# A change to a kernel

A Trainium2 kernel in Tile. Each change is traced through the code before it is run; then its result is given, and at the end why.

## The inputs

From the reference program:

~~~python
D_MODEL = 1024
BATCH = 1
SEQ = 512
DEPTH = 1
N_META = 16
D_FF = 2816
RET_HEADS = 4
RET_DK = 256
RET_DV = 512
RET_CHUNK = 128
ATT_HEADS = 8
ATT_DH = 128
IDX_HEADS = 8
IDX_DH = 64
TOPK_MAX = 256
DSA_QBLOCK = 32
ROPE_THETA = 10000.0
EPS = 1e-6
RET_QK = RET_HEADS * RET_DK
RET_V = RET_HEADS * RET_DV
ATT_W = ATT_HEADS * ATT_DH
IDX_Q = IDX_HEADS * IDX_DH
IN_SPLITS = (RET_QK, RET_QK, RET_V, RET_V, ATT_W, ATT_W, ATT_W, IDX_Q, IDX_DH, IDX_HEADS, D_MODEL, D_MODEL)
D_IN = sum(IN_SPLITS)
kernel_name = 'hybrid_retention_dsa_macaron'
_drawn_inputs = setup_inputs
def setup_inputs(seed: int = 0) -> dict:
    key = jax.random.key(seed)
    ks = jax.random.split(key, 16)
    f32 = jnp.float32
    def dense(k, fan_in, fan_out):
        return jax.random.normal(k, (DEPTH, fan_in, fan_out), f32) * fan_in ** -0.5
    def gain(k, shape):
        return 1.0 + 0.02 * jax.random.normal(k, shape, f32)
    return {
        'x': jax.random.normal(ks[0], (BATCH, SEQ, D_MODEL), f32),
        'meta_tokens': jax.random.normal(ks[1], (N_META, D_MODEL), f32),
        'ffn1_norm': gain(ks[2], (DEPTH, D_MODEL)),
        'ffn1_w_gate': dense(ks[3], D_MODEL, D_FF),
        'ffn1_w_up': dense(ks[4], D_MODEL, D_FF),
        'ffn1_w_down': dense(ks[5], D_FF, D_MODEL),
        'mix_norm': gain(ks[6], (DEPTH, D_MODEL)),
        'w_in': dense(ks[7], D_MODEL, D_IN),
        'w_ret_out': dense(ks[8], RET_V, D_MODEL),
        'w_att_out': dense(ks[9], ATT_W, D_MODEL),
        'w_mix_out': dense(ks[10], D_MODEL, D_MODEL),
        'ffn2_norm': gain(ks[11], (DEPTH, D_MODEL)),
        'ffn2_w_gate': dense(ks[12], D_MODEL, D_FF),
        'ffn2_w_up': dense(ks[13], D_MODEL, D_FF),
        'ffn2_w_down': dense(ks[14], D_FF, D_MODEL),
        'final_norm': gain(ks[15], (D_MODEL,)),
    }
def setup_inputs(seed=0):
    import zlib
    import numpy as np
    out = dict(_drawn_inputs(seed))
    spreads = {}
    factors = {'ffn1_norm': 5.001, 'mix_norm': 3.563, 'ffn2_norm': 7.467, 'final_norm': 2.86}
    for name, (base, spread) in spreads.items():
        noise = np.random.default_rng([zlib.crc32(name.encode()), seed]).standard_normal(out[name].shape)
        drawn = base * np.exp(spread * noise) if base else spread * noise
        out[name] = __import__('jax').numpy.asarray(drawn.astype(out[name].dtype))
    for name, factor in factors.items():
        out[name] = (out[name] * factor).astype(out[name].dtype)
    return out
~~~

## The kernel

This version passes the check below. Parts that the changes do not touch are left out, as marked.

~~~python
import math
from contextlib import ExitStack
import numpy as np
import concourse.bass as bass
import concourse.tile as tile
from concourse import mybir
from concourse.masks import make_identity
from concourse._compat import with_exitstack
F32 = mybir.dt.float32
F32R = mybir.dt.float32r
AF = mybir.ActivationFunctionType
ALU = mybir.AluOpType
PSUM = bass.MemoryType.PSUM
DRAM = bass.MemoryType.DRAM
P = 128
D = 1024
KD = D // P
S = 512
NM = 16
T = S + NM
TX = 576
WPAD = 64
# ... lines 23 to 40 left out
KQ = [0, 112, 240, 256, 496]
UB = 240
# ... lines 43 to 68 left out
def kernel_body(ctx: ExitStack, tc: tile.TileContext, x, meta, g1, wg1, wu1, wd1, gm,
# ... lines 70 to 77 left out
    def pool(name, bufs=1, space=None, side=None):
# ... lines 79 to 81 left out
        return tc.tile_pool(name=name, bufs=bufs, reuse_waits="tile", **kw)
    cpool = ctx.enter_context(tc.tile_pool(name="cpool", bufs=1))
    xpool = ctx.enter_context(tc.tile_pool(name="xpool", bufs=1))
    wpool = ctx.enter_context(tc.tile_pool(name="wpool", bufs=2))
    dpool = ctx.enter_context(tc.tile_pool(name="dpool", bufs=1, space=DRAM))
# ... lines 87 to 95 left out
    def split(src, hi, lo, eng=nc.vector):
        nc.scalar.activation(hi, src, AF.Copy)
        eng.tensor_tensor(lo, src, hi.bitcast(F32), ALU.subtract)
    def split_gain(src, gain, hi, lo):
        ins = nc.scalar.activation(hi, src, AF.Identity, scale=gain)
        nc.vector.scalar_tensor_tensor(lo, src, gain, hi.bitcast(F32), ALU.mult, ALU.subtract)
        return ins
    w_at = [8]
    def load_w(src, nk, n):
        raw = wpool.tile([P, 2048], F32, tag="raw", name="raw", bufs=2)
# ... lines 106 to 108 left out
    def split_w(v, eng=nc.vector):
        nk, n = v.shape[1], v.shape[2]
        hi = wpool.tile([P, 1024 + WPAD], F32R, tag="whi", name="whi", bufs=3)[:, w_at[0] :]
        lo = wpool.tile([P, 1024 + WPAD], F32R, tag="wlo", name="wlo", bufs=3)[:, w_at[0] :]
        hv = hi[:, : nk * n].rearrange("p (k c) -> p k c", k=nk)
        lv = lo[:, : nk * n].rearrange("p (k c) -> p k c", k=nk)
        split(v, hv, lv, eng)
        return hv, lv
    def mm3(outs, w, xs, nk, first=True, last=True, onto=False, between=()):
        wh, wl = w
        for k in range(nk):
# ... lines 120 to 123 left out
            for i, (a, b) in enumerate(((wh, xh), (wh, xl), (wl, xh))):
                for o, sl in outs:
                    nc.tensor.matmul(o, a[:, k, :], b[:, sl], start=first and k == 0 and i == 0,
# ... lines 127 to 143 left out
    def new_x(k, at=0):
# ... lines 145 to 157 left out
    def tmp():
        if tp.get("make"):
            return tp["make"]()
        return tp["pool"].tile([P, T], F32, tag="tmp", name="tmp", bufs=tp["bufs"])
    def folded(ssum, f, t, n=S):
# ... lines 163 to 165 left out
        nc.vector.tensor_tensor(ssum[up, :n], ssum[up, :n], t[up], ALU.add)
# ... lines 167 to 180 left out
    def rstd_of(col, n, dim, dst, sp, psum, tail, apart=False):
        nb = -(-n // P)
        ms = sp.tile([P, 5], F32, tag="ms", name="ms", bufs=2)
        nc.vector.tensor_scalar(ms[:, :nb], col[:, :nb], 1.0 / dim, EPS, ALU.mult, ALU.add)
# ... lines 185 to 216 left out
    def add_square(h, ssum, first, tpool, n=T, bufs=2, eng=nc.gpsimd):
        if first:
            nc.scalar.activation(ssum[:, :n], h, AF.Square)
        else:
            sq = tpool.tile([P, wide(n)], F32, tag="sq", name="sq", bufs=bufs)
            nc.scalar.activation(sq[:, :n], h, AF.Square)
            eng.tensor_tensor(ssum[:, :n], ssum[:, :n], sq[:, :n], ALU.add)
# ... lines 224 to 238 left out
    nc.gpsimd.memset(xlast, 0.0)
    def new_ident2(p):
        tp["ident2"] = p.tile([P, P // 2], F32, tag="ident2", name="ident2")
        nc.gpsimd.tensor_tensor(tp["ident2"], ident[:, : P // 2], ident[:, P // 2 :], ALU.add)
    def in_two(src, hi, lo):
# ... lines 244 to 280 stand in the diff
        def __init__(self, n, width, wg, wu):
            self.n, self.th, self.width, self.wg, self.wu = n, n // 2, width, wg, wu
            self.one, self.two = slice(0, n // 2), slice(n // 2, n)
            self.hid, self.xn, self.ts, self.behind = {}, [], {}, []
        def wsum(self):
            return self.sums.tile([P, 4 * self.n], F32, tag="wsum", name="wsum", bufs=2)
        def room(self, name):
            return self.rooms.tile([P, 4, self.th], F32, tag=name, name=name, bufs=2)
# ... lines 289 to 297 left out
        def hidden(self, f, src, which=(0, 1)):
# ... lines 299 to 305 left out
            return in_two(src, *(hid[f, 2] if len(which) == 2 else hid[f + which[0]]))
        def spare(self, c, name):
            return self.hidp.tile([P, 2, self.width], F32, tag=f"h{c}2", name=name)[:, :, : self.n]
        def gate_of(self, src, t, norm):
            nc.vector.tensor_tensor(t, src, norm, ALU.mult)
            nc.scalar.activation(t, t, AF.Silu)
            nc.vector.tensor_tensor(t, t, norm, ALU.mult)
            return t
# ... lines 314 to 318 left out
        def new_scaled(self):
            self.xn.append(self.wsum().rearrange("p (k t) -> p k t", k=4))
# ... lines 321 to 325 left out
        def add_t(self, n, a, b):
            self.ts[n] = self.room(("g", "st")[n % 2 == 0])
            nc.vector.tensor_tensor(self.ts[n], a, b, ALU.subtract)
        def split_t(self, n):
            split(self.ts[n], *self.tsum(n))
# ... lines 331 to 333 left out
        def moving(self, name):
# ... lines 335 to 337 left out
            k0, sl = {"B11": (0, self.one), "B21": (4, self.one), "B22": (4, self.two)}[name]
            return lambda k: tuple(t[:, sl] for t in xs(k + k0))
# ... lines 340 to 343 left out
        def seven(self, src_w, f, take, soon=False):
            d, th = {}, self.th
            c1, c2 = slice(0, P), slice(P, 2 * P)
            def product(ps, w, j, name, first):
                mm3([(ps[:, :th], slice(0, th))], [t[:, j : j + 4, :] for t in w], self.moving(name), 4, first, True, not first)
            def copy(name, ps):
                d[name] = self.rooms.tile([P, th], F32, tag=name, name=name, bufs=2)
                nc.scalar.activation(d[name], ps[:, :th], AF.Copy)
            def pre1():
                d["raw"] = load_w(src_w[:, f * P : (f + 2) * P], KD, 2 * P)
            def pre2():
                raw = d["raw"]
                s = d["s"] = self.wsum()[:, : 16 * P].rearrange("p (a k c) -> p a k c", a=4, k=4)
                nc.vector.tensor_tensor(s[:, 1], raw[:, :4, c2], raw[:, 4:, c2], ALU.add)
# ... lines 358 to 362 left out
            def run1(w, lower):
                d["X"], d["Z"], d["Y"] = (self.bank(f"psq{c}") for c in "XZY")
                product(d["X"], w, 0, "B11", True)
                copy("p1", d["X"])
                lower()
                product(d["Z"], w, 4, "B21", True)
                take(0, d["Z"], d["p1"])
                self.catch_up()
            def run2(w, lower):
                product(d["X"], w, 0, "T2", False)
                copy("u2", d["X"])
                lower()
                product(d["Y"], w, 4, "T1", True)
                copy("p5", d["Y"])
            def run3(w, lower):
                product(d["X"], w, 0, "T3", False)
                take(3, d["X"], d["p5"])
                lower()
                self.next_sum4()
                product(d["Y"], w, 4, "B22", False)
                take(1, d["Y"], d["u2"])
            def run4(w, lower):
                product(d["X"], w, 0, "T4", False)
                if not soon:
                    lower()
                take(2, d["X"], None)
# ... lines 389 to 394 left out
        def pair_steps(self, f, soon):
            d, th = {}, self.th
            def take_gate(i, ps, other):
                if i == 0:
                    d["g"], d["st"] = self.room("g"), self.room("st")
                g, st = d["g"], d["st"]
                if other is not None:
                    nc.vector.tensor_tensor(g[:, i], ps[:, :th], other, ALU.add)
# ... lines 403 to 408 left out
            def take_up(i, ps, other):
                if i == 0:
                    d["u"] = self.room("g")
                u, st = d["u"], d["st"]
                tiles = u.rearrange("p (a b) t -> p a (b t)", a=2)
                if other is not None:
                    nc.vector.tensor_tensor(u[:, i], ps[:, :th], other, ALU.add)
# ... lines 416 to 437 left out
    if True:
# ... lines 439 to 465 left out
        half = (slice(0, D // 2), slice(D // 2, D))
        xt = [st_pool.tile([n, D], F32, tag=f"xt{b}", name=f"xt{b}") for b, (_, n) in enumerate(bounds)]
# ... lines 468 to 477 left out
        first_raw = [wpool.tile([P, 2048], F32, tag="raw", name="raw", bufs=2)[:, : KD * P]
                     .rearrange("p (k c) -> p k c", k=KD) for _ in range(2)]
        lo, hi = slice(0, 4), slice(4, 8)
        for cs, ks in zip(half, (lo, hi)):
# ... lines 482 to 485 left out
        for b in range(2, 5):
            load_x(b, slice(0, D))
# ... lines 488 to 514 left out
        def new_w():
            return [wpool.tile([P, 1024 + WPAD], F32R, tag=n, name=n, bufs=3)[:, w_at[0] : w_at[0] + 1024]
                    .rearrange("p (k c) -> p k c", k=KD) for n in ("whi", "wlo")]
# ... lines 518 to 533 left out
        junk = st_pool.tile([P, D], F32, tag="junk", name="junk")
        with tc.manual_schedule(engines={mybir.EngineType.PE, mybir.EngineType.Activation, mybir.EngineType.DVE}):
# ... lines 536 to 544 left out
            first = [turned(0, (0, 2)), turned(0, (1, 3))]
            taken(first[0], 0)
            taken(first[1], 0)
            weights(0, lo)
# ... lines 549 to 551 left out
            first += [turned(0, (4, 6)), turned(0, (5, 7))]
            gate_part(0, 0, (0, 1), (2,))
            taken(first[0], 1)
            taken(first[1], 1)
            gate_part(0, 0, (2,))
            gate_part(0, 0, (3,))
            weights(0, hi)
            keep_busy(2)
            taken(first[2], 0)
            taken(first[3], 0)
# ... lines 562 to 564 left out
            kept(first[0], True)
            for k in range(6):
                gate_part(1, 0, (k,), (0, 1))
            taken(first[2], 1)
            taken(first[3], 1)
            kept(first[1], True)
# ... lines 571 to 575 left out
            kept(first[2], False)
            taken(second[0], 0)
            kept(second[0], False)
            kept(first[3], True)
# ... lines 580 to 612 left out
            norm = rstd_of(sums, T, D, R, fp, lambda: psr, 0)
# ... lines 614 to 633 left out
        with tc.manual_schedule(engines=BUSY):
# ... lines 635 to 648 left out
            ts = s1.spare("h", "t")
# ... lines 650 to 667 left out
            ts = s1.spare("h", "t")
# ... lines 669 to 679 left out
        def down(f0, nf, taken_by):
            raws = {}
            steps = []
            for c in range(KD):
# ... lines 684 to 688 left out
                def run(w, lower, c=c):
# ... lines 690 to 707 left out
        steps = down(0, 4, keep_sums)
# ... lines 709 to 717 left out
        first, second = slice(0, 2 * P), slice(2 * P, 4 * P)
# ... lines 719 to 728 left out
        def room(name):
# ... lines 730 to 736 left out
        loads = {0: 2, 2: 2, 4: 1, 5: 2, 7: 2}
# ... lines 738 to 755 left out
        ts = {}
# ... lines 757 to 767 left out
        def early_step(i):
# ... lines 769 to 773 left out
            def run(w, lower):
# ... lines 775 to 858 left out
        class Values:
# ... lines 860 to 909 left out
            def steps(self, nxt, beside):
# ... lines 911 to 913 left out
                def step(i):
# ... lines 915 to 919 left out
                    def run(w, lower):
# ... lines 921 to 925 left out
                            d["Z"] = [sm_tile("psvZ") for _ in range(2)]
# ... lines 927 to 942 left out
                                nc.vector.tensor_tensor(r, d["Z"][t].rearrange("p (c d) -> p c d", c=4), r, ALU.add)
# ... lines 944 to 960 left out
        def gate_step(c0, i):
# ... lines 962 to 964 left out
            def run(w, lower):
# ... lines 966 to 978 left out
        pipe = steps_through(steps)
# ... lines 980 to 1017 left out
    w_at[0] = 0
# ... lines 1019 to 1024 left out
    def rope_swap(ps, cos, sin, half, n, eng=nc.gpsimd):
        a, b = tmp(), tmp()
        av, bv = a[:, :n], b[:, :n]
        for r in range(0, P, 2 * half):
            lo, hi = slice(r, r + half), slice(r + half, r + 2 * half)
# ... lines 1030 to 1080 left out
    def split_values(raw, parts, apart=False):
        src, (hi, lo) = raw[:, 2:4], (p[:, 2:4, :] for p in parts)
        split(raw[:, :2], *(p[:, :2, :] for p in parts))
        nc.scalar.activation(hi, src, AF.Copy)
        late = lambda: nc.vector.tensor_tensor(lo, src, hi.bitcast(F32), ALU.subtract)
# ... lines 1086 to 1097 left out
        at = [32 * i for i in range(1, 3) if order[i] == "h"][0]
        nc.scalar.activation(t[at : at + NM], src, AF.Copy)
        at = 32 * order.index("l")
# ... lines 1101 to 1118 left out
    if True:
# ... lines 1120 to 1130 left out
            heads[0]["raw"] = [rt.tile([P, S], F32, tag="to", name="vraw", bufs=4) for _ in range(4)]
# ... lines 1132 to 1142 left out
        def index_queries(i):
            late = slice(P, S)
# ... lines 1145 to 1206 left out
        def decayed(h):
# ... lines 1208 to 1210 left out
            for kb in range(5):
# ... lines 1212 to 1220 left out
                u0 = UB + NM + KQ[kb] - kb * P
# ... lines 1222 to 1244 left out
            t = rt.tile([P, S], F32, tag="to", name="to", bufs=4)
# ... lines 1246 to 1289 left out
        def tiles(key, src, c0, n, nk=KD, width=P):
# ... lines 1291 to 1301 left out
        def pair():
            next(picks["pairs"], None)
        def proj(name, sl, between, behind):
            def run(w, lower):
# ... lines 1306 to 1317 left out
        def gates_of(h):
# ... lines 1319 to 1348 left out
                    picks["steps"] = select_steps()
# ... lines 1350 to 1365 left out
            if h == 0:
                run0 = runs[0]
                def first(w, lower):
# ... lines 1369 to 1380 left out
        def queries_keys(h):
# ... lines 1382 to 1400 left out
            def k0(ps):
# ... lines 1402 to 1414 left out
            inside = ((2, pair), (4, pair), (6, pair)) if h == 1 else ()
            return (steps_of(tiles(("rq", h), w_in, OFF_RQ + h * DK, 2), [proj("psrq", REAL, ((5, pair),) if h == 1 else (), q0), proj("psrq", REAL, (), q1)])
                    + steps_of(tiles(("rk", h), w_in, OFF_RK + h * DK, 2), [proj("psrk", None, (), k0), proj("psrk", None, inside, k1)]))
        def outputs(h, beside):
            def step(i):
                def run(w, lower):
                    if h == 0 and i == 0:
                        ixs.close()
                        ap = mx["acc"] = accs.enter_context(pool("acc", 1, side="right"))
                        acc_r.extend(ap.tile([P, S], F32, tag=f"accr{c}", name=f"accr{c}") for c in range(KD))
# ... lines 1425 to 1435 left out
                    for j in range(2):
# ... lines 1437 to 1445 left out
                        else:
                            TT(a, ps, a, ALU.add)
# ... lines 1448 to 1450 left out
                return run
# ... lines 1452 to 1488 left out
        with tc.manual_schedule(engines=BUSY):
            for _ in range(4):
                next(pipe)
# ... lines 1492 to 1518 left out
        with tc.manual_schedule(engines=BUSY):
            for _ in pipe:
# ... lines 1521 to 1523 left out
        raw = vr["raw"]
# ... lines 1525 to 1542 left out
    with pool("ao") as ao:
        vo = [ao.tile([P, AH, S], F32R, tag=f"vo{i}", name="vo") for i in range(2)]
        ao_parts = [(vo[0][:, c, :], vo[1][:, c, :]) for c in range(AH)]
        with pool("at") as at:
# ... lines 1547 to 1556 left out
            land = [at.tile([P, S - q0], F32, tag=f"land{kb}", name=f"land{kb}") for kb, q0 in enumerate(Q0)]
            land.append(at.tile([NM, NM], F32, tag="land4", name="land4"))
# ... lines 1559 to 1584 left out
            def score(j, q, k):
# ... lines 1586 to 1598 left out
                nc.vector.tensor_tensor_reduce(s[:, :n], sv, bias[j], 1.0, MARK, ALU.add,
# ... lines 1600 to 1612 left out
            def turn(h):
                for j in (2, 1, 0, 3):
                    m = min(-(-(NM + P * (j + 1)) // 32), 16)
                    nc.vector.transpose(cross[:, :m, j, :], prob[j][:, : 32 * m].rearrange("p (b k) -> p b k", k=32))
                nc.vector.transpose(crosst, prob[3][:, S : S + 32])
                d = pd[h % 2]
                for a in range(4):
                    nc.gpsimd.dma_start(d.rearrange("(b i) a c -> a i b c", i=32)[a],
                                        cross[32 * a : 32 * a + 32].rearrange("p b j c -> p b (j c)"))
                nc.gpsimd.dma_start(land[4], crosst[96 : 96 + NM, NM:])
            def turned(h):
                for kb, q0 in enumerate(Q0):
                    nc.sync.dma_start(land[kb].rearrange("p (a c) -> p a c", a=4),
                                      pd[h % 2, kb * P : (kb + 1) * P, :, q0 // 4 :])
            def turned_parts():
                parts = []
                for kb, q0 in enumerate(Q0):
                    ph, pl = part_tiles(kb, S - q0)
                    split(land[kb], ph, pl)
                    parts.append((ph, pl))
                split_rows(land[4], tp["p"][:, :NM], "hlh")
                return parts
            def weigh_turned(h, parts, v):
# ... lines 1636 to 1645 left out
                split(*(t.rearrange(f"p ({o}) -> p a j c", a=4, j=4) for o, t in zip(("a j c", "j a c", "j a c"), (ps, *ao_parts[h]))))
# ... lines 1647 to 1688 left out
            for h in range(AH):
# ... lines 1690 to 1709 left out
                if h == 1:
                    vrs.close()
                    crp = crs.enter_context(pool("cross", 1, side="right"))
                    cross = crp.tile([P, 16, 4, 32], F32, tag="cross", name="cross")
                    for j in range(3):
                        nc.gpsimd.memset(cross[:, 4 * j + 5 :, j, :], 0.0)
                if 0 < h and more:
                    turn(h)
# ... lines 1718 to 1728 left out
        mgp = mgs.enter_context(pool("mgp", 1, side="right"))
        mg = []
        def mo_raw(c):
            def pre():
                if c % 2 == 0:
# ... lines 1734 to 1740 stand in the diff
            tp.update(pool=ou, bufs=3)
            sa = []
            n_left = ga.at
            while ga.at < ga.n:
                sa.append(gate_a(sm_tile("psga")))
            cols = Cols(w_ao, 0, KD)
            for c in range(KD):
# ... lines 1748 to 1756 left out
                nc.vector.tensor_tensor(t, t, acc_r[c], ALU.add)
                if c > 5:
                    next(pipe)
                    next(pipe)
# ... lines 1761 to 1765 left out
    hTok = [hpool.tile([P, D], F32, tag=f"hTok{b}", name=f"hTok{b}") for b in range(4)]
# ... lines 1767 to 1774 left out
    late, f2 = [], {}
    def catch_up():
        now, late[:] = late[:], []
        for do in now:
            do()
    def to_tokens(c, hc):
        half, j = divmod(c, 4)
        for g in range(2):
            t = hTok[2 * half + g]
            nc.vector.transpose(t.rearrange("p (b j i) -> p b j i", j=4, i=32)[:, :, j, :],
                                hc[:, g * 2 * P : (g + 1) * 2 * P].rearrange("p (b i) -> p b i", i=32))
            if j == 3:
                for a in range(4):
                    nc.gpsimd.dma_start(hx[g * 2 * P : (g + 1) * 2 * P, half, a].rearrange("(b q) e -> q b e", q=32),
# ... lines 1789 to 1791 left out
        where, tag = ((omp, "hc0"), (omp, "hc1"), (bp, "caus"), (bp, "score3"))[c % 4]
        hcs[c] = where.tile([P, S], F32, tag=tag, name="hc")
        nc.gpsimd.dma_start(hcs[c], hd[c])
    hts = dpool.tile([2, 2, 4 * P, 4, 64], F32, name="hts")
# ... lines 1796 to 1803 stand in the diff
            self.order = self.FIRST if self.first else self.LATER
        def load(self, n):
            src, r0 = (wg2, wu2)[int(n[0]) - 1], (int(n[1]) - 1) * 4 * P
            t = self.q[n] = places.tile([P, 4, S], F32, tag=f"w{n}", name=f"w{n}")[:, :, : self.n]
# ... lines 1808 to 1810 left out
        def wsum(self, n, j):
            q = self.q
            if n == 1 and j == 0:
                q["s"] = places.tile([P, 4, S], F32, tag="ws", name="ws")[:, :, : self.n]
            o, a, b, op = {1: ("s", "21", "22", ALU.add), 2: ("11", "s", "11", ALU.subtract),
                           3: ("21", *(("22", "11"), ("11", "21"))[self.first], ALU.subtract), 4: ("12", "12", "11", ALU.subtract)}[n]
            TT(*(q[t][:, j : j + 2] for t in (o, a, b)), op)
        def tokens(self, name, k, t):
            ts = slice(t * P, (t + 1) * P)
            if name[0] == "T" and name != "T1":
                return [p[:, int(name[1]) - 2, k, ts] for p in f2["tt"]]
# ... lines 1822 to 1828 stand in the diff
            t = f2["rooms"].tile([P, 1024], F32, tag=f"r{c}", name=name)
            self.room[c] = t.rearrange("p (t c) -> p t c", t=2)[:, :, : self.n]
            return self.room[c]
        def copy(self, c, name, bank):
            nc.scalar.activation(self.new_room(c, name), self.d[bank], AF.Copy)
        def add(self, c, bank):
            TT(self.room[c], self.d[bank], self.room[c], ALU.add)
        def silu(self, c, half):
            t = self.room[c]
            for i in range(2):
                nc.scalar.activation(t[:, i], t[:, i], AF.Silu, scale=rcol[:, 2 * half + i : 2 * half + i + 1])
# ... lines 1840 to 1864 stand in the diff
        def steps(self, posts):
            def step(i):
                n, name, bank_ = self.order[i // 2]
                j, onto = i % 2 * 2, bank_ in [p[2] for p in self.order[: i // 2]]
                def run(w, lower):
                    if i == 0 and self.first:
# ... lines 1871 to 1874 left out
                    for t in range(2):
# ... lines 1876 to 1878 left out
                                nc.tensor.matmul(ps[:, t], a, b[:, k, :], start=not onto and j + k + m == 0,
                                                 stop=j + k == 3 and m == 2, skip_group_check=onto)
                        if t == 0:
                            lower()
# ... lines 1883 to 1889 stand in the diff
    def enter():
        oms.close()
        mgs.close()
        accs.close()
        sel.close()
        mixps.close()
        f2["ps"] = ctx.enter_context(pool("f2ps", 1, PSUM))
        f2["rooms"] = ctx.enter_context(pool("rooms2", 1))
        f2["h4"] = ctx.enter_context(pool("h4", 1))
        f2["later"] = ExitStack()
        tt = f2["later"].enter_context(pool("tt2", 1))
        f2["tt"] = [tt.tile([P, 3, 4, 2 * P], F32R, tag=f"t{c}", name=f"t{c}") for c in "hl"]
    ts1 = RR[:, :1024].rearrange("p (k t) -> p k t", k=4)
    tsum = {}
    def first_t(k):
# ... lines 1905 to 1911 stand in the diff
            TT(tsum[2], xn[1][:, :, two], ts1, ALU.subtract)
        elif n == 3:
            TT(tsum[3], xn[1][:, :, two], xn[0][:, :, two], ALU.subtract)
        else:
            TT(tsum[2], xn[1][:, :, one], tsum[2], ALU.subtract)
    def split_t(n):
        late.append(in_two(tsum[2 if n == 4 else n], *(t[:, n - 2] for t in f2["tt"])))
    def squares(b):
        nc.scalar.activation(RR[:, :1024], hTok[b], AF.Square, accum_out=tok[:, b : b + 1])
    def token_norm():
        nc.vector.tensor_scalar(tok[:, 8:12], tok[:, :4], 1.0 / D, EPS, ALU.mult, ALU.add)
        nc.gpsimd.tensor_tensor(rcol, tok[:, 8:12], mhalf[:, :4], ALU.pow)
    def fetch_tokens():
        for b in range(4):
            nc.gpsimd.dma_start(hTok[b], hx[b * P : (b + 1) * P].rearrange("t h a e -> t (h a e)"))
    beside_mo = {
        0: (lambda: u0.load("21"),), 1: (lambda: u0.load("22"),),
        2: (lambda: u0.load("11"), lambda: u0.wsum(1, 0)),
        3: (lambda: u0.load("12"), lambda: u0.wsum(1, 2)),
# ... lines 1931 to 1937 stand in the diff
        mm3([(ps, slice(0, S))], w, lambda k: mg[k], KD)
        lower()
        catch_up()
        hc, xc = hcs.pop(c), xn[c // 4][:, c % 4, :]
        TT(hc, ps, hc, ALU.add)
        nc.scalar.activation(xc, hc, AF.Identity, scale=gains[:, 2, c : c + 1])
        sl = one if c < 4 else slice(0, S)
        low = in_two(xc[:, sl], *(t[:, sl] for t in new_x(c)))
# ... lines 1946 to 1955 left out
    def in_order(b, c, ps):
        t = hTok[b][:, c * S : (c + 1) * S]
        o = home[b, c] = free.pop()
        for a in range(4):
            view = [x.rearrange("p (j a i) -> p a j i", a=4, i=32)[:, a] for x in (o, ps)]
            STT(view[0], view[1], 0.5, t[:, a * P : (a + 1) * P].rearrange("p (j i) -> p j i", i=32), ALU.mult, ALU.add)
        free.append(t)
    def add_sums(b, c, ps, q=slice(0, S)):
# ... lines 1964 to 1966 left out
        STT(t, ps, 0.5, t, ALU.mult, ALU.add)
    def products(parts, u, b, k, w, j, first, last):
        h, l = u.stationary(k, b)
        for i, (a, m) in enumerate(((h, w[0]), (h, w[1]), (l, w[0]))):
# ... lines 1971 to 1977 stand in the diff
            t = f2["ps"].tile([P, 1024], F32, tag=t, name="psd")
            banks += [t[:, :S], t[:, S:]]
        return banks
# ... lines 1981 to 1993 stand in the diff
            if k0 == 0 and first:
                banks.extend(new_down(("d0", "d1") if b3 == wide else ("x", "z")))
            for b in range(4):
                o, sl = (banks[b], wide) if b < 3 or b3 == wide else (banks[b][:, b3], b3)
                for k in range(2):
                    products([(o, sl)], u, b, k0 + k, w, k, first and k0 + k == 0, last and k0 + k == u.nf - 1)
# ... lines 2000 to 2002 left out
            if parts:
                f2["kept"] = w
            for do in posts:
                do()
            if last and k0 == u.nf - 2:
# ... lines 2008 to 2014 left out
                else:
                    late.append(take)
        return (pre, lambda: d["raw"], run, 0) + ((parts,) if parts else ())
    fin = {}
    def finish(b, c):
# ... lines 2020 to 2024 left out
        if c == 0:
            nc.vector.tensor_scalar(sums[:, b, 0:1], sums[:, b, 0:1], 1.0 / D, EPS, ALU.mult, ALU.add)
            return None
        ms = p.tile([P, 2], F32, tag="fms", name="fms", bufs=4)
        nc.vector.tensor_scalar(ms[:, 0:1], sums[:, b, 1:2], 1.0 / D, sums[:, b, 0:1], ALU.mult, ALU.add)
# ... lines 2030 to 2040 left out
    def h4_tile(c):
        return f2["h4"].tile([P, 2, S], F32R, tag=f"h{c}", name=f"h{c}")
    def posts_of(u):
        i = u.i
        nxt = units[i + 1] if i + 1 < len(units) else None
        prev = units[i - 1] if i else None
        at = {j: [] for j in range(14)}
        def put(j, *do):
# ... lines 2049 to 2069 stand in the diff
            put(b, lambda: late.append(prev.hidden(0)))
            put(4, lambda: u.wsum(3, 0))
            put(5, lambda: u.copy("B", "u2", "X"), lambda: u.wsum(3, 2))
            put(6, lambda: u.wsum(4, 0))
# ... lines 2074 to 2091 stand in the diff
        for j, s in enumerate(wo[i]):
            steps.append(s)
            if j in places_:
                steps.append(places_[j])
    def four(u, posts):
        banks = ([], [])
# ... lines 2098 to 2111 stand in the diff
        u5.new_hidden(hid_tile)
        late.append(u5.hidden(1))
    steps.append(down(u4, 0, 0, c0, last=False, posts=(second_half,)))
    steps.append(down(u4, 1, 0, c1, last=False, posts=(lambda: u5.hidden(0)(),), parts=kept_parts, b3=slice(0, S // 2)))
    steps.append(down(u5, 0, 0, c0, first=False))
    steps.append(down(u5, 0, 2, c0, first=False, taken_by=finish))
    with tc.manual_schedule(engines=BUSY):
        for _ in range(n_units):
            next(pipe)
    f2["later"].close()
    fp = fin["p"] = ctx.enter_context(pool("f2"))
    fin["gfb"] = fp.tile([P, D], F32, tag="gfb", name="gfb")
    nc.scalar.dma_start(fin["gfb"], gf.partition_broadcast(P))
    fin["sums"] = fp.tile([P, 4, 16], F32, tag="sums", name="sums")
    fin["hg"] = [fp.tile([P, D], F32, tag=f"hg{b}", name=f"hg{b}") for b in range(4)]
    with tc.manual_schedule(engines=BUSY):
        for _ in pipe:
            pass
    raw = load_w(wd2[u5.f0 * P : (u5.f0 + 4) * P, S:], 4, 512)
    ws = [split_w(raw[:, i : i + 2, :]) for i in (0, 2)]
    with tc.manual_schedule(engines=BUSY):
        part = slice(0, S // 2)
        ends = [(c1[b], wide) for b in range(3)] + [(c1[3][:, part], part)]
        for b, end in enumerate(ends):
            for k in range(4):
                products([end], u5, b, k, ws[k // 2], k % 2, False, k == 3)
        part = slice(S // 2, S)
        ends.append((new_down(("d0",))[0][:, : S // 2], part))
        for k in range(2):
            products(ends[4:], u4, 3, k, f2["kept"], k, k == 0, False)
        for k in range(4):
            products(ends[4:], u5, 3, k, ws[k // 2], k % 2, False, k == 3)
# ... lines 2144 to 2151 left out
        for i, (ps, q) in enumerate(ends[3:]):
# ... lines 2153 to 2158 left out
            if i == 0:
                nc.vector.tensor_scalar(sums[:, 3, 0:1], sums[:, 3, 1:2], 1.0 / D, sums[:, 3, 0:1], ALU.mult, ALU.add)
        ms = fp.tile([P, 2], F32, tag="fms", name="fms", bufs=4)
        nc.vector.tensor_scalar(ms[:, 0:1], sums[:, 3, 2:3], 1.0 / D, sums[:, 3, 0:1], ALU.mult, ALU.add)
# ... lines 2163 to 2169 left out
def kernel(**inputs):
# ... lines 2171 to 2176 left out
    for name, a in given.items():
        arrays[f"in_{name}_dram"] = a
        args.append(nc.dram_tensor(f"in_{name}_dram", a.shape, mybir.dt.from_np(a.dtype), kind="ExternalInput").ap())
    for i, (shape, dtype) in enumerate(_OUTS):
        dt = mybir.dt.from_np(np.dtype(dtype))
        args.append(nc.dram_tensor(f"out_{i}_dram", shape, dt, kind="ExternalOutput").ap())
# ... lines 2183 to 2186 left out
~~~

## The check

Each version is built for the chip and then run in the instruction-level simulator with its race detector on. The run must end, and the outputs must be finite and agree with the reference within bounds. A version can fail by a data race, a semaphore race, a deadlock, NaN or inf, wrong values, a read of memory that it has not written, or a refusal by the build. The simulator fills memory that was never written with NaN and refuses most reads of bytes that still belong to an earlier tile. Tile gives a tile its slot at its first write; tiles of one tag take their slots in the order in which the code first writes them, while other ready work may be reordered; a deadlock over slots is found when the kernel is built.

## Change 1, to the kernel above

~~~diff
--- before.py
+++ after.py
@@ -244,37 +244,39 @@
         nc.scalar.activation(hi, src, AF.Copy)
         return lambda: nc.vector.tensor_tensor(lo, src, hi.bitcast(F32), ALU.subtract)
     BUSY = {mybir.EngineType.PE, mybir.EngineType.Activation, mybir.EngineType.DVE}
-    def steps_through(steps):
-        ws = {}
+    def steps_through(steps, lead=lambda i: 2):
+        ws, at = {}, {"upper": 2, "lower": 2}
         def pre(i):
             if i < len(steps):
                 steps[i][0]()
         def upper(i):
-            if i < len(steps):
-                v = steps[i][1]()
-                n, c = v.shape[1:]
-                at = (*steps[i], w_at[0])[3]
-                if len(steps[i]) > 4:
-                    hi, lo = steps[i][4]()
-                else:
-                    hi, lo = (wpool.tile([P, 1024 + WPAD], F32R, tag=t, name=t, bufs=3)[:, at : at + n * c]
-                              .rearrange("p (k c) -> p k c", k=n) for t in ("whi", "wlo"))
-                ws[i] = (hi, lo, in_two(v, hi, lo))
-        def lower(i):
-            if i < len(steps):
-                ws[i][2]()
+            v = steps[i][1]()
+            n, c = v.shape[1:]
+            at_ = (*steps[i], w_at[0])[3]
+            if len(steps[i]) > 4:
+                hi, lo = steps[i][4](n, c)
+            else:
+                hi, lo = (wpool.tile([P, 1024 + WPAD], F32R, tag=t, name=t, bufs=3)[:, at_ : at_ + n * c]
+                          .rearrange("p (k c) -> p k c", k=n) for t in ("whi", "wlo"))
+            ws[i] = (hi, lo, in_two(v, hi, lo))
+        def lowers():
+            while at["lower"] < at["upper"]:
+                ws[at["lower"]][2]()
+                at["lower"] += 1
         for i in range(4):
             pre(i)
         for i in range(2):
             upper(i)
             yield
-            lower(i)
+            ws[i][2]()
             yield
         i = 0
         while i < len(steps):
             pre(i + 4)
-            upper(i + 2)
-            steps[i][2](ws.pop(i)[:2], lambda: lower(i + 2))
+            while at["upper"] <= min(i + lead(i), len(steps) - 1):
+                upper(at["upper"])
+                at["upper"] += 1
+            steps[i][2](ws.pop(i)[:2], lowers)
             yield
             i += 1
     class Sevens:
@@ -1734,7 +1736,8 @@
                     raws["mo", c] = load_w(w_mo[:, c * P : (c + 2) * P], KD, 2 * P)
             return pre, lambda: raws["mo", c // 2 * 2][:, :, c % 2 * P : (c % 2 + 1) * P]
         steps = []
-        pipe = steps_through(steps)
+        lead_from, lead_to = KD, []
+        pipe = steps_through(steps, lambda i: 3 if i >= lead_from and (not lead_to or i < lead_to[0]) else 2)
         steps += [(*mo_raw(c), lambda w, lower, c=c: mo_run[0](c, w, lower)) for c in range(KD)]
         mo_run = []
         with pool("ou") as ou:
@@ -1796,8 +1799,8 @@
     class Rows:
         LATER = [("11", "B11", "X"), ("12", "B21", "Z"), ("11", "T2", "X"), ("s", "T1", "Y"),
                  ("21", "T3", "X"), ("12", "B22", "Y"), ("22", "T4", "X")]
-        FIRST = [("11", "B11", "X"), ("12", "B21", "Z"), ("12", "B22", "V"), ("11", "T2", "X"),
-                 ("s", "T1", "Y"), ("21", "T3", "X"), ("22", "T4", "X")]
+        FIRST = [("11", "B11", "X"), ("12", "B21", "Z"), ("s", "T1", "Y"), ("11", "T2", "X"),
+                 ("12", "B22", "Y"), ("21", "T3", "X"), ("22", "T4", "X")]
         def __init__(self, i, f0, nf):
             self.i, self.f0, self.nf, self.n = i, f0, nf, nf * P
             self.first, self.q, self.d, self.room = i == 0, {}, {}, {}
@@ -1822,7 +1825,7 @@
             late_half = name in ("T1", "B22")
             return [p[:, late_half * 2 * P :][:, ts] for p in xs(k + 4 * (name[1] == "2" and name[0] == "B"))]
         def bank(self, name):
-            tag = {"X": ("x", "d0")[self.first], "V": "d1"}.get(name, "z")
+            tag = {"X": ("x", "d0")[self.first], "Y": ("z", "d1")[self.first]}.get(name, "z")
             t = f2["ps"].tile([P, 1024], F32, tag=tag, name=f"psq{name}")
             self.d[name] = t.rearrange("p (t c) -> p t c", t=2)[:, :, : self.n]
         def new_room(self, c, name):
@@ -1840,25 +1843,26 @@
         def gated(self, c, up, gate, half):
             for i in range(2):
                 STT(self.room[c][:, i], up[:, i], rcol[:, 2 * half + i : 2 * half + i + 1], gate[:, i], ALU.mult, ALU.mult)
-        def turn(self, c, to, land, half):
+        def turn(self, c, to, half):
             src = self.room[c]
-            n = 2 * self.n
-            cross = f2["rooms"].tile([P, 1024], F32, tag=f"r{to}", name="cross")[:, :n].rearrange("p (b c t) -> p b c t", t=2, c=32)
+            cross = f2["rooms"].tile([P, 1024], F32, tag=f"r{to}", name="cross")[:, : 2 * self.n].rearrange("p (b c t) -> p b c t", t=2, c=32)
             for t in range(2):
                 nc.vector.transpose(cross[:, :, :, t], src[:, t].rearrange("p (b k) -> p b k", k=32))
             d = hts[self.i % 2, half, : self.n]
             for a in range(4):
                 nc.gpsimd.dma_start(d.rearrange("(b i) a e -> a i b e", i=32)[a],
                                     cross[32 * a : 32 * a + 32].rearrange("p b c t -> p b (c t)"))
-            t = f2["rooms"].tile([P, 1024], F32, tag=f"r{land}", name="land")[:, :n].rearrange("p (k e) -> p k e", k=self.nf)
+        def fetch(self, land, half):
+            d = hts[self.i % 2, half, : self.n]
+            t = f2["rooms"].tile([P, 1024], F32, tag=f"r{land}", name="land")[:, : 2 * self.n].rearrange("p (k e) -> p k e", k=self.nf)
             self.d["land", half] = t
-            nc.gpsimd.dma_start(t, d.rearrange("(k p) a e -> p k (a e)", p=P))
+            nc.sync.dma_start(t, d.rearrange("(k p) a e -> p k (a e)", p=P))
         def new_hidden(self, make):
             self.hid = [make(c) for c in "hl"]
         def hidden(self, half):
             sl = slice(half * 2 * P, (half + 1) * 2 * P)
             views = [t.rearrange(o, t=2) for t, o in zip((self.d.pop(("land", half)), *(h[:, : self.nf, sl] for h in self.hid)),
-                                                         ("p k (q t) -> p k q t", "p k (t q) -> p k q t", "p k (t q) -> p k q t"))]
+                                                         ("p k (q t) -> p k t q", "p k (t q) -> p k t q", "p k (t q) -> p k t q"))]
             return in_two(*views)
         def stationary(self, k, b):
             return [h[:, k, b * P : (b + 1) * P] for h in self.hid]
@@ -1883,7 +1887,7 @@
                             catch_up()
                     for do in posts.get(i, ()):
                         do()
-                return (lambda: None, lambda: self.q[n][:, j : j + 2], run)
+                return (lambda: None, lambda: self.q[n][:, j : j + 2], run, 0)
             return [step(i) for i in range(14)]
     units = [Rows(i, f0, nf) for i, (f0, nf) in enumerate(((0, 4), (4, 4), (8, 4), (12, 4), (16, 2), (18, 4)))]
     u0 = units[0]
@@ -1905,7 +1909,7 @@
         low = in_two(ts1[:, k], *(t[:, two] for t in xs(k)))
         late.append(low)
     def new_t(n):
-        t = f2["rooms"].tile([P, 1024], F32, tag="rD" if n == 2 else "rC", name=f"ts{n}") if n < 4 else None
+        t = f2["rooms"].tile([P, 1024], F32, tag="rD" if n == 2 else "rB", name=f"ts{n}") if n < 4 else None
         if n < 4:
             tsum[n] = t.rearrange("p (k t) -> p k t", k=4)
         if n == 2:
@@ -1931,7 +1935,7 @@
         4: (lambda: TT(ts1, xn[0][:, :, two], xn[0][:, :, one], ALU.subtract), lambda: first_t(0), lambda: first_t(1)),
         5: (lambda: first_t(2), lambda: first_t(3), lambda: u0.wsum(3, 0)),
         6: (lambda: u0.wsum(3, 2),),
-        7: (lambda: u0.wsum(2, 0), lambda: u0.wsum(2, 2), fetch_tokens),
+        7: (fetch_tokens,),
     }
     def mo_tile(c, w, lower):
         ps = sm_tile("psmo")
@@ -1971,7 +1975,7 @@
             for ps, cs in parts:
                 nc.tensor.matmul(ps, a, m[:, j, cs], start=first and i == 0, stop=last and i == 2)
     wide = slice(0, S)
-    down_raw = []
+    down_raw, last_raw = [], []
     def new_down(names):
         banks = []
         for t in names:
@@ -1981,13 +1985,12 @@
     def down(u, c, k0, banks, first=True, last=True, posts=(), taken_by=None, parts=None, b3=wide):
         d = {}
         def pre():
-            if len(down_raw) % 2 == 0:
-                d["t"] = wpool.tile([P, 2048], F32, tag="raw", name="raw", bufs=2).rearrange("p (k c) -> p k c", k=4)
-                down_raw.append(d["t"])
-                d["raw"] = d["t"][:, :2]
-            else:
-                d["raw"] = down_raw[-1][:, 2:]
-                down_raw.append(None)
+            held = last_raw if (u.i, c, k0) in ((4, 1, 0), (5, 0, 0)) else down_raw
+            if not held:
+                t = wpool.tile([P, 2048], F32, tag="raw", name="raw", bufs=2).rearrange("p (h k c) -> p h k c", h=2, k=2)
+                held.extend(t[:, i] for i in range(2))
+            held.append(held.pop(0))
+            d["raw"] = held[-1]
             rows = slice((u.f0 + k0) * P, (u.f0 + k0 + 2) * P)
             nc.sync.dma_start(d["raw"], wd2[rows, c * S : (c + 1) * S].rearrange("(k p) c -> p k c", p=P))
         def run(w, lower):
@@ -2049,21 +2052,21 @@
             at[j] += do
         gate_of = lambda c, half: lambda: u.silu(c, half)
         if u.first:
-            put(0, lambda: u.wsum(4, 0))
-            put(1, lambda: u.copy("A", "p1", "X"), lambda: u.wsum(4, 2))
+            put(0, lambda: u.wsum(2, 0))
+            put(1, lambda: u.copy("A", "p1", "X"), lambda: u.wsum(2, 2))
             put(2, lambda: new_t(2))
             put(3, lambda: split_t(2), lambda: u.add("A", "Z"))
-            put(4, lambda: new_t(3))
-            put(5, lambda: split_t(3), lambda: squares(0), lambda: squares(1))
-            put(6, lambda: new_t(4), lambda: squares(2), lambda: squares(3), token_norm)
-            put(7, lambda: u.copy("B", "u2", "X"), lambda: split_t(4), gate_of("A", 0))
-            put(9, lambda: u.copy("C", "p5", "Y"), lambda: u.add("B", "Y"), lambda: u.add("B", "V"), gate_of("B", 1))
+            put(4, lambda: u.wsum(4, 0))
+            put(5, lambda: u.copy("C", "p5", "Y"), lambda: u.wsum(4, 2), lambda: new_t(3), lambda: squares(0))
+            put(6, lambda: split_t(3), lambda: squares(1), lambda: new_t(4), lambda: squares(2))
+            put(7, lambda: u.copy("B", "u2", "X"), lambda: split_t(4), lambda: squares(3), token_norm)
+            put(8, gate_of("A", 0))
+            put(9, lambda: u.add("B", "Y"), gate_of("B", 1))
             put(11, lambda: u.add("C", "X"))
-            loads = {6: "11", 8: "12", 9: "21", 11: "22"}
+            loads = {5: "11", 7: "12", 8: "21", 10: "22"}
         else:
             make = h4_tile if prev.nf == 2 else hid_tile
-            a, b = (1, 3) if u.nf == 4 else (2, 4)
-            put(0, lambda: u.wsum(2, 0))
+            a, b = (2, 4) if u.nf == 4 else (4, 6)
             put(a, lambda: prev.new_hidden(make), lambda: late.append(prev.hidden(1)))
             put(1, lambda: u.copy("A", "p1", "X"), lambda: u.wsum(2, 2))
             put(3, lambda: u.add("A", "Z"), gate_of("A", 0))
@@ -2074,18 +2077,20 @@
             put(7, lambda: u.copy("C", "p5", "Y"), lambda: u.wsum(4, 2))
             put(9, lambda: u.add("C", "X"))
             put(11, lambda: u.add("B", "Y"), gate_of("B", 1))
-            loads = {4: "11", 7: "21", 9: "12", 11: "22"}
-        put(12, lambda: u.gated("C", u.room["C"], u.room["B"], 1), lambda: u.turn("C", "D", "C", 1))
-        put(13, lambda: u.gated("A", u.d["X"], u.room["A"], 0), lambda: late.append(lambda: u.turn("A", "B", "D", 0)))
+            loads = {6: "21", 7: "11", 9: "12", 11: "22"}
+        put(12, lambda: u.gated("C", u.room["C"], u.room["B"], 1), lambda: u.turn("C", "D", 1), lambda: u.fetch("C", 1))
+        put(13, lambda: u.gated("A", u.d["X"], u.room["A"], 0), lambda: late.append(turn_rest))
+        def turn_rest():
+            u.turn("A", "B", 0)
+            u.fetch("D", 0)
         if nxt:
             for j, n in loads.items():
                 put(j, lambda n=n: nxt.load(n))
         if u.first:
-            late_sums = [lambda: nxt.wsum(1, 0), lambda: nxt.wsum(1, 2)]
-            put(13, lambda: late.extend(late_sums))
+            put(13, lambda: late.extend(sums_of(nxt)))
         return at
     def sums_of(u):
-        return (lambda: u.wsum(1, 0), lambda: u.wsum(1, 2))
+        return (lambda: u.wsum(1, 0), lambda: u.wsum(1, 2), lambda: u.wsum(2, 0))
     wo = [u.steps(posts_of(u)) for u in units]
     steps += wo[0]
     def woven(i, places_):
@@ -2098,14 +2103,23 @@
         return [down(u, c, k0, banks[c], posts=p) for (c, k0), p in zip(((0, 0), (0, 2), (1, 0), (1, 2)), posts)]
     for i in (1, 2, 3):
         d = four(units[i - 1], ((), (), (), sums_of(units[i + 1])))
-        woven(i, dict(zip((4, 7, 10, 13), d)))
+        woven(i, dict(zip((7, 9, 11, 13), d)))
     d = four(units[3], ((), sums_of(units[5]), (), ()))
-    woven(4, {6: d[0], 13: d[1]})
+    woven(4, {8: d[0], 13: d[1]})
     woven(5, {6: d[2], 13: d[3]})
     n_units = len(steps)
+    pair = []
+    def other_parts(n, c):
+        if not pair:
+            t = wpool.tile([P, 2048], F32R, tag="raw", name="wpair", bufs=2)
+            pair.extend((t[:, :1024], t[:, 1024:]))
+        return [t[:, : n * c].rearrange("p (k c) -> p k c", k=n) for t in pair]
+    for i in range(lead_from + 3, n_units - 2, 4):
+        steps[i] = (*steps[i], other_parts)
+        lead_to[:] = [i]
     u4, u5 = units[4:]
     c0, c1 = [], []
-    def kept_parts():
+    def kept_parts(n, c):
         t = places.tile([P, 4, S], F32R, tag="w11", name="kept")
         return t[:, 0:2], t[:, 2:4]
     def second_half():
~~~

### Trace

1. The hunks, in order.
 - `steps_through`: takes `lead`, tracks `at["upper"]` and `at["lower"]`; `lowers()` finishes every pending lo; the fifth step element is called with `(n, c)`. Touches tags `whi`, `wlo`.
 - `pipe`: lead 3 from step 8 until `lead_to[0]`.
 - `Rows.FIRST`: T1 third, B22 fifth, no V bank.
 - `bank`: Y of the first unit goes to `d1`.
 - `turn` split into `turn` and `fetch`; the fetch moves to `nc.sync`; the `hidden` views are reordered.
 - `steps`: tuples gain a 0.
 - `new_t`: tile 3 moves to `rB`. `beside_mo[7]` loses `wsum(2, *)`.
 - `down`: one `raw` tile reused by halves, and `last_raw`.
 - `posts_of`: posts and loads move. `sums_of` gains `wsum(2, 0)`.
 - Weave positions change; `other_parts` places every fourth step in a `raw` slot; `kept_parts(n, c)`.

2. Indices. mo steps are 0..7 and unit 0 is 8..21. Units 1, 2, 3 take 18 steps each: 22..39, 40..57, 58..75. Unit 4 is 76..91 and unit 5 is 92..107, so `n_units` is 108. The range gives 11, 15, ..., 103 and `lead_to` is [103]. In unit 1: l0..l7 = 22..29, d0=30, l8=31, l9=32, d1=33, l10=34, l11=35, d2=36, l12=37, l13=38, d3=39.

3. Do three `whi` slots hold four live steps? At i=8, `at["upper"]` is 10, so steps 10 and 11 are prepared. Steps 8, 9, 10 hold slots and 11 is in the pair. At i=9 step 12 takes the slot of 8; at i=11 step 14 takes the slot of 10. At i=12 step 15 rewrites the pair, after the matmuls of 11 in program order. At i=102 the live set 102..105 contains 103. At i=103 the limit is 105, so nothing is added; at 104 step 106 takes the slot of 102. Every window of four holds one pair step, so this closes.

4. Does `lowers` reach each lo before use? At i=8 it finishes 10 and 11 together. Afterwards, up to i=102, it finishes i+3 within step i; from i=104 on it finishes i+2, and i+2 in the earlier pipelines, as before. The lambda `lead` is first called when the while loop starts. Only four `next(pipe)` calls happen in the mo section, all in the prologue. The fifth element is index 4 only where index 3 is 0: Rows tuples now have `run, 0`, and down tuples already did. Other five-element steps in left-out lines cannot be seen.

5. `raw` has two slots. The four mo tiles are all read by the upper of step 7, at i=5. The pair is written at i=8 and `down_raw` first at `pre(30)`, at i=26. `last_raw` is first written by `pre(109)` at i=105, after the last pair matmuls at 103. The final `load_w` comes after all uses of both. No cycle of slots appears. A pair half is 1024 words and a step is 2 x 512 at most, so the views fit, and the size equals the existing tag.

6. Are half tiles of `down_raw` rewritten too early? d2 of unit 1 refills half 0 in `pre(36)` at i=32; d0 was split fully at i=27. d3 refills half 1 at i=35; d1 was split at i=30. At the end 107 is the sixteenth down and uses half 1; 108 refills half 0 at 104, after 99 was split at 96. 111 refills half 1 at 107, after 107 was split at 105. 109 and 110 have their own halves. Closed.

7. Do the in-place sums of unit 0 keep each needed value? `wsum(3, *)` needs the original 11 and 21, and runs at mo steps 5 and 6. `wsum(2, 0)` now runs after l0 and `wsum(2, 2)` after l1; l0 and l1 were split at mo 6 and mo 7. T2's l6 is prepared at l3. `wsum(4, 0)` after l4 follows the split of l2 at l0, and B22's l8 is prepared at l5; `wsum(4, 2)` after l5 precedes l9's upper at l6. Loads at 5, 7, 8, 10 follow the last reads: 11 in `wsum(4, 2)` earlier in the same post, 12 split at l6, 21 split at l8, 22 split at l10. Closed.

8. Later units. For unit 1 the sums are `late` at 21, run at 22 by `catch_up()`. l0 was split at 19, so `wsum(2, 0)` cannot spoil it. l4=26 is prepared at 23, after it; l5=27 at 24, after `wsum(2, 2)` of post 1. l8=31 at 28 follows post 4; l9=32 at 29 follows post 5; l10=34 at 31 and l11=35 at 32 follow posts 6 and 7. Unit 5: l8=101 at 98, l9=102 at 99, l10=103 at 100 after post 6 at 98, l11=104 at 101. Unit 2's `wsum(2, 0)` runs at 39, its l0 having been split at 37. All close.

9. One oddity: `loads = {6: "21", ...}` stands before l9's upper reads the old 21 at 29. Does the DMA overwrite it, or hang? It writes a new tile of tag `w21`, which gets its slot at that write, and the old tile stays until all its readers finish. The split of l9 needs `wsum(3, 2)` and a free `whi` slot, and neither waits on this load. The DMA is delayed, with no cycle. The other loads of these units come after their last reads.

10. Is the first unit's algebra intact? X holds p1, copied at post 1, then adds T2 and is copied as u2 at post 7. Y holds T1, copied as p5 at post 5, then adds B22; post 9 adds that to B. X adds T3, added to C at 11, and T4 by 13. The sums equal those of LATER. `onto` withholds start for Y's second group in `d1`, which the Trainium skill's PSUM page says accumulates where the bits are set. Each t half is its own 2 KiB bank. `d1` is reused by downs only at 30, after post 9.

11. Room tags. ts2 in rD is split at post 3, lo at l4, overwritten by `new_t(4)` at post 6. ts3 in rB is written at post 5, split at post 6 with lo at l7's catch_up, before `u2` takes rB at post 7. ts4's lo runs at l8, and T3 and T4 start at l10 and l12. `squares(0)` overwrites RR at post 5, after ts1's last read at post 2. `rcol` is made at post 7 and first used at post 8.

12. Turn and hidden. `fetch("C", 1)` follows the transposes from C; `turn_rest` runs in the next step's `catch_up()`. Land C is read at post 2 with lo at l3, land D at 4 (4 and 6 for unit 4); rC is renewed at post 7 and rD at 12. Is the fetch on another queue unordered? The DMA page says queues give no order, but `hts` is a tracked DRAM tile, so the wait is generated. The pairing of views is kept: (q t) against (t q), both now as `t q`. Three free dimensions existed before on the `h` side.

13. Names. `pair = []` rebinds the earlier `def pair()`, whose object is already in its tuples by then. In `posts_of`, `turn_rest` and `sums_of` are looked up only when the posts run. Nothing fails here.

14. No fault was found. The riskiest new access is the load of 21 ahead of l9's read, closed by the slot waiting for the old tile's readers; next is the pair in the `raw` tag, closed by the windows of step 3 and the slots of step 5. What remains is left-out code using a fifth step element. The forecast is a pass.

Verdict before the run: it passes the check (chance of passing: 83 in 100).

### Result

The version passed the check. It also gave the right result on a Trainium2 chip.

## Why change 1 passed

A near version deadlocked:

~~~text
DeadlockException: Deadlock detected!
Tile raw_12162 (needed by I-12163, InstDMACopy from kernel.py::1995) is waiting for a slot of tag 'raw' (without tag= or offset=, a tile's tag is its name) of pool 'wpool' (bufs=2); all of that tag's slots are held by wpair_11771, wpair_11772.
Tile w11_12159 (needed by I-12160, InstDMACopy from kernel.py::1813) is waiting for a slot of tag 'w11' (without tag= or offset=, a tile's tag is its name) of pool 'places2' (bufs=1); all of that tag's slots are held by w11_11905.
[cut]
~~~

From that version to this one:

~~~diff
--- before.py
+++ after.py
@@ -1986,5 +1986,5 @@
         d = {}
         def pre():
-            held = down_raw if u.i < 5 else last_raw
+            held = last_raw if (u.i, c, k0) in ((4, 1, 0), (5, 0, 0)) else down_raw
             if not held:
                 t = wpool.tile([P, 2048], F32, tag="raw", name="raw", bufs=2).rearrange("p (h k c) -> p h k c", h=2, k=2)
@@ -2078,5 +2078,5 @@
             put(9, lambda: u.add("C", "X"))
             put(11, lambda: u.add("B", "Y"), gate_of("B", 1))
-            loads = {3: "11", 7: "21", 9: "12", 11: "22"}
+            loads = {6: "21", 7: "11", 9: "12", 11: "22"}
         put(12, lambda: u.gated("C", u.room["C"], u.room["B"], 1), lambda: u.turn("C", "D", 1), lambda: u.fetch("C", 1))
         put(13, lambda: u.gated("A", u.d["X"], u.room["A"], 0), lambda: late.append(turn_rest))
@@ -2112,5 +2112,6 @@
     def other_parts(n, c):
         if not pair:
-            pair.extend(wpool.tile([P, 2048], F32R, tag="raw", name="wpair", bufs=2).rearrange("p (h c) -> p h c", h=2)[:, i] for i in range(2))
+            t = wpool.tile([P, 2048], F32R, tag="raw", name="wpair", bufs=2)
+            pair.extend((t[:, :1024], t[:, 1024:]))
         return [t[:, : n * c].rearrange("p (k c) -> p k c", k=n) for t in pair]
     for i in range(lead_from + 3, n_units - 2, 4):
~~~

The easiest place to break was tag `raw`: `bufs=2`, and the change puts a long-lived weight buffer there. `other_parts` serves steps 11, 15, ..., 103 from one buffer, first written while step 8 runs, so its slot is not released before step 103's matmuls. The four `raw` tiles of the mo steps are split before that. The first down step is 30, whose `pre` runs at step 26 and needs the other slot. One line keeps it right: `t = wpool.tile([P, 2048], F32R, tag="raw", name="wpair", bufs=2)`, halved into hi and lo.

The near version called `wpool.tile` inside the generator, once per `i in range(2)`, so two tiles took both slots. Its message says so: `raw_12162` waits and the slots "are held by wpair_11771, wpair_11772". Their release needs step 103, which the manual schedule places after step 30 on the tensor engine, and step 30 needs the raw load. The rule, a tile holds its slot until its last access, comes from the message and the code. The `w11_12159` wait is likely a consequence: the old tile is still read by `wsum(4, 2)`, queued behind the stalled split. The message does not name that pair.

The trace in hindsight. The forecast was right. Step 5 decided it: the last `raw` of the mo steps is split at i=5, the pair is written at i=8, `down_raw` at i=26, and `last_raw` at i=105 after the pair's end at 103, so two slots suffice. It took the pair as a single slot without quoting the single `wpool.tile` call that makes it so. Step 4 left a doubt about fifth step elements in left-out lines, and step 14 called the early load of 21, which step 9 had closed, the riskiest new access; the pass settles both in the build and the simulator, and the correct chip result agrees.

To carry over. When a long-lived buffer is moved into a tag that other tiles rotate through, count how many `tile()` calls it makes against `bufs`, and check that its last reader is not placed after work that needs more slots than remain.
